# Gate projection of both SwiGLU blocks moved to a seven-product 2×2 block scheme, interleaved with the up and down projections, with the PSUM tags regrouped

A Trainium2 kernel in Tile, reviewed for correctness before it was run.

## The reference

~~~python
import jax, jax.numpy as jnp
from jax import lax
import numpy as np
D_MODEL = 2048
BATCH = 1
SEQ = 256
DEPTH = 1
GRID_W = 64
PLE_DIM = 256
D_ATTN = D_MODEL // 2
D_CONV = D_MODEL - D_ATTN
N_HEADS = 8
HEAD_DIM = D_ATTN // N_HEADS
N_CONV_GROUPS = 8
CONV_W = 3
WIN_ROWS_MAX = 8
WIN_COLS = 16
D_FF = 5632
RMS_EPS = 1e-6
D_IN = 3 * D_ATTN + 3 * D_CONV
kernel_name = 'hybrid_natten_shortconv_macaron_block'
def _rmsnorm(x, g):
    x32 = x.astype(jnp.float32)
    y = x32 * lax.rsqrt(jnp.mean(x32 * x32, axis=-1, keepdims=True) + RMS_EPS)
    return (y * g.astype(jnp.float32)).astype(x.dtype)
def _group_rmsnorm(x, g, n_groups):
    b, s, c = x.shape
    xg = x.reshape(b, s, n_groups, c // n_groups).astype(jnp.float32)
    y = xg * lax.rsqrt(jnp.mean(xg * xg, axis=-1, keepdims=True) + RMS_EPS)
    return (y.reshape(b, s, c) * g.astype(jnp.float32)).astype(x.dtype)
def _swiglu(x, wg, wu, wd):
    return (jax.nn.silu(x @ wg) * (x @ wu)) @ wd
def _neighbourhood_attention(q, k, v, rpb):
    b, s, h, dh = q.shape
    rows = s // GRID_W
    kr = min(WIN_ROWS_MAX, rows)
    r = jnp.arange(rows)
    row_start = jnp.clip(r - kr // 2, 0, rows - kr)
    row_idx = row_start[:, None] + jnp.arange(kr)[None, :]
    c = jnp.arange(GRID_W)
    col_start = jnp.clip(c - WIN_COLS // 2, 0, GRID_W - WIN_COLS)
    in_win = (c[None, :] >= col_start[:, None]) & (c[None, :] < col_start[:, None] + WIN_COLS)
    qg = q.reshape(b, rows, GRID_W, h, dh)
    kg = k.reshape(b, rows, GRID_W, h, dh)[:, row_idx]
    vg = v.reshape(b, rows, GRID_W, h, dh)[:, row_idx]
    scores = jnp.einsum('brqhd,brkwhd->bhrqkw', qg, kg).astype(jnp.float32) * (dh ** -0.5)
    rel_r = row_idx - r[:, None]
    rel_c = jnp.clip(c[None, :] - c[:, None], -(WIN_COLS - 1), WIN_COLS - 1)
    bias = rpb[:, rel_r[:, None, :, None] + (WIN_ROWS_MAX - 1),
               rel_c[None, :, None, :] + (WIN_COLS - 1)]
    scores = scores + bias.astype(jnp.float32)[None]
    scores = jnp.where(in_win[:, None, :], scores, -1e30)
    probs = jax.nn.softmax(scores, axis=(-2, -1))
    out = jnp.einsum('bhrqkw,brkwhd->brqhd', probs.astype(v.dtype), vg)
    return out.reshape(b, s, h * dh)
def _short_conv(u, w, bias):
    s = u.shape[1]
    pad = CONV_W // 2
    up = jnp.pad(u, ((0, 0), (pad, CONV_W - 1 - pad), (0, 0)))
    y = up[:, 0:s] * w[0]
    for j in range(1, CONV_W):
        y = y + up[:, j:j + s] * w[j]
    return y + bias
def setup_inputs(seed: int = 0) -> dict:
    key = jax.random.key(seed)
    ks = jax.random.split(key, 24)
    f32 = jnp.float32
    def nrm(k, shape, scale):
        return jax.random.normal(k, shape, f32) * scale
    def gain(k, shape):
        return 1.0 + 0.02 * jax.random.normal(k, shape, f32)
    L, D = DEPTH, D_MODEL
    return {
        'x': nrm(ks[0], (BATCH, SEQ, D), 1.0),
        'p': nrm(ks[1], (DEPTH, BATCH, SEQ, PLE_DIM), 1.0),
        'ffn1_norm': gain(ks[2], (L, D)),
        'ffn1_wg': nrm(ks[3], (L, D, D_FF), D ** -0.5),
        'ffn1_wu': nrm(ks[4], (L, D, D_FF), D ** -0.5),
        'ffn1_wd': nrm(ks[5], (L, D_FF, D), D_FF ** -0.5),
        'mix_norm': gain(ks[6], (L, D)),
        'w_in': nrm(ks[7], (L, D, D_IN), D ** -0.5),
        'rpb': nrm(ks[8], (L, N_HEADS, 2 * WIN_ROWS_MAX - 1, 2 * WIN_COLS - 1), 0.1),
        'conv_w': nrm(ks[9], (L, CONV_W, D_CONV), CONV_W ** -0.5),
        'conv_b': nrm(ks[10], (L, D_CONV), 0.01),
        'attn_out_norm': gain(ks[11], (L, D_ATTN)),
        'conv_out_norm': gain(ks[12], (L, D_CONV)),
        'w_out': nrm(ks[13], (L, D_ATTN + D_CONV, D), (D_ATTN + D_CONV) ** -0.5),
        'ffn2_norm': gain(ks[14], (L, D)),
        'ffn2_wg': nrm(ks[15], (L, D, D_FF), D ** -0.5),
        'ffn2_wu': nrm(ks[16], (L, D, D_FF), D ** -0.5),
        'ffn2_wd': nrm(ks[17], (L, D_FF, D), D_FF ** -0.5),
        'ple_norm': gain(ks[18], (L, D)),
        'ple_w_gate': nrm(ks[19], (L, D, D), D ** -0.5),
        'ple_w_proj': nrm(ks[20], (L, PLE_DIM, D), PLE_DIM ** -0.5),
        'final_norm': gain(ks[21], (D,)),
    }
def reference(x, p, ffn1_norm, ffn1_wg, ffn1_wu, ffn1_wd, mix_norm, w_in, rpb, conv_w, conv_b,
              attn_out_norm, conv_out_norm, w_out, ffn2_norm, ffn2_wg, ffn2_wu, ffn2_wd,
              ple_norm, ple_w_gate, ple_w_proj, final_norm):
    b, s, _ = x.shape
    splits = [D_ATTN, 2 * D_ATTN, 3 * D_ATTN, 3 * D_ATTN + D_CONV, 3 * D_ATTN + 2 * D_CONV]
    h = x
    for i in range(DEPTH):
        h = h + 0.5 * _swiglu(_rmsnorm(h, ffn1_norm[i]), ffn1_wg[i], ffn1_wu[i], ffn1_wd[i])
        a = _rmsnorm(h, mix_norm[i])
        z = a @ w_in[i]
        q, k, v, gate_b, gate_c, u = jnp.split(z, splits, axis=-1)
        q = q.reshape(b, s, N_HEADS, HEAD_DIM)
        k = k.reshape(b, s, N_HEADS, HEAD_DIM)
        v = v.reshape(b, s, N_HEADS, HEAD_DIM)
        y_attn = _neighbourhood_attention(q, k, v, rpb[i])
        y_conv = gate_b * _short_conv(gate_c * u, conv_w[i], conv_b[i])
        mixed = jnp.concatenate([
            _group_rmsnorm(y_attn, attn_out_norm[i], N_HEADS),
            _group_rmsnorm(y_conv, conv_out_norm[i], N_CONV_GROUPS)], axis=-1)
        h = h + mixed @ w_out[i]
        h = h + 0.5 * _swiglu(_rmsnorm(h, ffn2_norm[i]), ffn2_wg[i], ffn2_wu[i], ffn2_wd[i])
        g = jax.nn.sigmoid(_rmsnorm(h, ple_norm[i]) @ ple_w_gate[i])
        h = h + g * (p[i] @ ple_w_proj[i])
    return _rmsnorm(h, final_norm)
_first_inputs = setup_inputs
def setup_inputs(seed=0):
    import zlib
    import numpy as np
    out = dict(_first_inputs(seed))
    spreads = {}
    factors = {'ffn1_norm': 5.02,
     'conv_b': 8.0,
     'attn_out_norm': 5.999,
     'conv_out_norm': 5.987,
     'ffn2_norm': 8.0,
     'ple_norm': 8.0,
     'final_norm': 2.763}
    for name, (base, spread) in spreads.items():
        noise = np.random.default_rng([zlib.crc32(name.encode()), seed]).standard_normal(out[name].shape)
        drawn = base * np.exp(spread * noise) if base else spread * noise
        out[name] = __import__('jax').numpy.asarray(drawn.astype(out[name].dtype))
    for name, factor in factors.items():
        out[name] = (out[name] * factor).astype(out[name].dtype)
    return out
_narrow_inputs = setup_inputs
def setup_inputs(seed=0):
    out = dict(_narrow_inputs(seed))
    wider = {'attn_out_norm': 5.97,
     'conv_out_norm': 5.98,
     'ple_norm': 12.0,
     'ple_w_gate': 3.52,
     'final_norm': 3.11}
    for name, times in wider.items():
        mean = out[name].mean()
        out[name] = (mean + times * (out[name] - mean)).astype(out[name].dtype)
    return out
_drawn_inputs = setup_inputs
def setup_inputs(seed=0):
    import zlib
    import numpy as np
    out = dict(_drawn_inputs(seed))
    spreads = {}
    factors = {}
    for name, (base, spread) in spreads.items():
        noise = np.random.default_rng([zlib.crc32(name.encode()), seed]).standard_normal(out[name].shape)
        drawn = base * np.exp(spread * noise) if base else spread * noise
        out[name] = __import__('jax').numpy.asarray(drawn.astype(out[name].dtype))
    for name, factor in factors.items():
        out[name] = (out[name] * factor).astype(out[name].dtype)
    return out
~~~

## The kernel before

This version passed the check below.

~~~python
from collections import deque
from contextlib import ExitStack
from functools import partial
import concourse.bass as bass
import concourse.tile as tile
from concourse import mybir
from concourse.masks import make_identity
from concourse._compat import with_exitstack
F32 = mybir.dt.float32
F32R = mybir.dt.float32r
BF16 = mybir.dt.bfloat16
AF = mybir.ActivationFunctionType
ALU = mybir.AluOpType
AX = mybir.AxisListType
PSUM = bass.MemoryType.PSUM
P = 128
D = 2048
DFF = 5632
KT = D // P
NC = D // 512
SEQ = 256
EPS = 1e-6
SCALE = 128.0 ** -0.5
NWARM = 9
COL = dict(ffn1=0, mix=16, ffn2=32, ple=48, attn=64, conv=72, cb=80, cw=88)
NCOL = 112
@with_exitstack
def block_kernel(ctx, tc, x, xT, pT, cols, fin, bias, mask,
                 wg1, wu1, wd1, win, wout, wg2, wu2, wd2, wpg, wpp, out):
    nc = tc.nc
    cpool = ctx.enter_context(tc.tile_pool(name="const", bufs=1))
    wpool = ctx.enter_context(tc.tile_pool(name="weights", bufs=1))
    work = ctx.enter_context(tc.tile_pool(name="work", bufs=2))
    small = ctx.enter_context(tc.tile_pool(name="small", bufs=4))
    psum = ctx.enter_context(tc.tile_pool(name="psum", bufs=4, space=PSUM))
    def act(out, in_, func=AF.Copy, **kw):
        nc.scalar.activation(out=out, in_=in_, func=func, **kw)
    stt = nc.vector.scalar_tensor_tensor
    tt = nc.vector.tensor_tensor
    def f(ap):
        return ap.bitcast(F32)
    col = cpool.tile([P, NCOL], F32, name="col")
    nc.sync.dma_start(out=col, in_=cols)
    ident = cpool.tile([P, P], F32, name="ident")
    make_identity(nc, ident)
    warm = cpool.tile([P, 1], F32, name="warm")
    nc.gpsimd.memset(warm, 1.0)
    act(warm, warm, AF.Silu)
    warm2 = work.tile([P, 512], BF16, tag="junk", name="warm2", bufs=1)
    nc.vector.memset(warm2, 0.0)
    wps = psum.tile([P, 512], F32, tag="tr", name="warm_ps")
    for i in range(NWARM):
        nc.tensor.matmul(wps, lhsT=warm2[:, 0:P], rhs=warm2, start=i == 0, stop=i == NWARM - 1)
    mhalf = cpool.tile([P, 8], F32, name="mhalf")
    nc.gpsimd.memset(mhalf, -0.5)
    h = [cpool.tile([P, D], F32, name=f"h{t}") for t in range(2)]
    aTh = [cpool.tile([P, 4, SEQ], F32R, name=f"aTh{c}") for c in range(4)]
    aTl = [cpool.tile([P, 4, SEQ], F32R, name=f"aTl{c}") for c in range(4)]
    def tr_ps(name):
        return psum.tile([P, 512], F32, tag="tr", name=name)
    def big(j, name):
        return (work.tile([P, 4, SEQ], F32R, tag=f"gh{j}", name=name + "h", bufs=1),
                work.tile([P, 4, SEQ], F32R, tag=f"gl{j}", name=name + "l", bufs=1))
    def wk(name):
        return work.tile([P, 512], F32, tag="wk", name=name, bufs=WK)
    WK = 9
    def fetch(src, name):
        raw = wpool.tile([P, 2048], F32, tag="raw", name=f"raw_{name}", bufs=4)
        nc.sync.dma_start(out=raw, in_=src)
        return raw
    def split(raw, o, name, parts=1):
        hi = wpool.tile([P, 1024], F32R, tag="whi", name=f"whi_{name}", bufs=5)
        lo = wpool.tile([P, 1024], F32R, tag="wlo", name=f"wlo_{name}", bufs=5)
        n = 1024 // parts
        for i in range(parts):
            sl = slice(i * n, (i + 1) * n)
            rsl = slice(o + i * n, o + (i + 1) * n)
            act(hi[:, sl], raw[:, rsl])
            tt(out=lo[:, sl], in0=raw[:, rsl], in1=f(hi[:, sl]), op=ALU.subtract)
        return hi, lo
    def mm3(ps, xh, xl, wh, wl, first, last):
        nc.tensor.matmul(ps, lhsT=xh, rhs=wh, start=first, stop=False)
        nc.tensor.matmul(ps, lhsT=xh, rhs=wl, start=False, stop=False)
        nc.tensor.matmul(ps, lhsT=xl, rhs=wh, start=False, stop=last)
    queue = deque()
    def pump(n=1):
        for _ in range(min(n, len(queue))):
            queue.popleft()()
    def unit(w, n, name, lhs, flush_at=None, starting=False, hook=None):
        ps = [psum.tile([P, 512], F32, tag="mm", name=f"{name}_{t}") for t in range(2)]
        ng = 4 if flush_at is not None else len(lhs)
        for g in range(ng):
            if g == flush_at:
                pump(len(queue))
            if starting:
                raw = wpool.tile([P, 2048], F32, tag="raw", name=f"raw_{name}_{g}", bufs=4)
                m = 1 if g == 0 else 2
                for i in range(0, 4, m):
                    load_xT(g, i, m)
                    isl = slice(i * 512, (i + m) * 512)
                    nc.sync.dma_start(out=raw[:, isl], in_=w[n, g][:, isl])
            else:
                raw = fetch(w[n, g], f"{name}_{g}")
                if hook is not None:
                    hook(g)
            xh, xl = lhs[g]
            for s in range(2):
                hi, lo = split(raw, s * 1024, f"{name}_{g}_{s}", 2 if starting else 1)
                for j in range(2):
                    k = s * 2 + j
                    kk = g * 4 + k
                    for t in range(2):
                        tsl = slice(t * P, (t + 1) * P)
                        mm3(ps[t], xh[:, k, tsl], xl[:, k, tsl],
                            hi[:, j * 512:(j + 1) * 512], lo[:, j * 512:(j + 1) * 512],
                            kk == 0, kk == ng * 4 - 1)
                pump()
        return ps
    aT = list(zip(aTh, aTl))
    def split_ps(ps, hi, lo):
        act(hi, ps)
        tt(out=lo, in0=ps, in1=f(hi), op=ALU.subtract)
    stats = {}
    nslot = {}
    def square_stat(which, i, t, o=None, n=512):
        if o is None:
            o = i * 512
        if (which, t) not in stats:
            stats[which, t] = small.tile([P, 5], F32, tag=f"ss{t}", name=f"ss_{which}_{t}", bufs=2)
            nslot[which, t] = 0
        nslot[which, t] += 1
        junk = work.tile([P, 512], F32, tag="junk", name=f"junk_{which}_{i}_{t}", bufs=1)
        act(junk[:, 0:n], h[t][:, o:o + n], AF.Square, accum_out=stats[which, t][:, i:i + 1])
    def rstd_of(which, only=None):
        nm = f"{which}_{only}"
        tsel = (0, 1) if only is None else (only,)
        n = len(tsel)
        s = small.tile([P, n], F32, tag="sm", name=f"sm_{nm}")
        for i, t in enumerate(tsel):
            nc.vector.tensor_reduce(out=s[:, i:i + 1], in_=stats[which, t][:, 0:nslot[which, t]],
                                    op=ALU.add, axis=AX.X)
        s2 = small.tile([P, n], F32, tag="sm2", name=f"sm2_{nm}")
        nc.vector.tensor_scalar(out=s2, in0=s, scalar1=1.0 / D, scalar2=EPS,
                                op0=ALU.mult, op1=ALU.add)
        r = small.tile([P, n], F32, tag="rstd", name=f"rstd_{nm}", bufs=4)
        nc.gpsimd.tensor_tensor(out=r, in0=s2, in1=mhalf[:, 0:n], op=ALU.pow)
        return r
    def next_aT(which, c, p):
        ps = tr_ps(f"trh_{which}_{c}_{p}")
        for kk in range(2):
            k = p * 2 + kk
            for t in range(2):
                nc.tensor.transpose(ps[:, kk * 256 + t * P:kk * 256 + (t + 1) * P],
                                    h[t][:, c * 512 + k * P:c * 512 + (k + 1) * P], ident)
        for kk in range(2):
            k = p * 2 + kk
            g = col[:, COL[which] + c * 4 + k:COL[which] + c * 4 + k + 1]
            act(aTh[c][:, k, :], ps[:, kk * 256:(kk + 1) * 256], scale=g)
            stt(out=aTl[c][:, k, :], in0=ps[:, kk * 256:(kk + 1) * 256], scalar=g,
                in1=f(aTh[c][:, k, :]), op0=ALU.mult, op1=ALU.subtract)
    def finish_chunk(which, c):
        for p in range(2):
            queue.append(partial(next_aT, which, c, p))
        for t in range(2):
            square_stat(which, c, t)
    xraw = {}
    def load_xT(c, k0, n):
        if c not in xraw:
            xraw[c] = work.tile([P, 4, SEQ], F32, tag="y", name=f"xT_{c}", bufs=2)
        raw = xraw[c]
        nc.sync.dma_start(out=raw[:, k0:k0 + n, :],
                          in_=xT[c].rearrange("p (k s) -> p k s", k=4)[:, k0:k0 + n, :])
        for k in range(k0, k0 + n):
            g = col[:, c * 4 + k:c * 4 + k + 1]
            act(aTh[c][:, k, :], raw[:, k, :], scale=g)
            stt(out=aTl[c][:, k, :], in0=raw[:, k, :], scalar=g, in1=f(aTh[c][:, k, :]),
                op0=ALU.mult, op1=ALU.subtract)
    def load_x(g):
        if g in (1, 2):
            t = g - 1
            nc.sync.dma_start(out=h[t], in_=x[t * P:(t + 1) * P, :])
            for c in range(4):
                square_stat("ffn1", c, t)
    def transpose_pair(z, p, name):
        ps = tr_ps(f"{name}_{p}")
        for kk in range(2):
            for t in range(2):
                nc.tensor.transpose(ps[:, kk * 256 + t * P:kk * 256 + (t + 1) * P],
                                    z[t][:, (p * 2 + kk) * P:(p * 2 + kk + 1) * P], ident)
        return ps.rearrange("p (k s) -> p k s", k=2)
    def pair_major(z, p, name, dst):
        hi, lo = dst
        tp = transpose_pair(z, p, name)
        split_ps(tp, hi[:, 2 * p:2 * p + 2, :], lo[:, 2 * p:2 * p + 2, :])
    def swiglu(nm, nxt, wg, wu, wd, first):
        rstd = None
        chunk = 0
        for third, cnt in enumerate((4, 4, 3)):
            gs = []
            for j in range(cnt):
                fc = chunk + j
                pg = unit(wg, fc, f"{nm}g{fc}", aT, starting=first and fc == 0)
                if first and fc == 0:
                    pu = unit(wu, fc, f"{nm}u{fc}", aT, hook=load_x)
                if rstd is None:
                    rstd = rstd_of(nm)
                sg = []
                for t in range(2):
                    s = wk(f"{nm}sg{fc}_{t}")
                    act(s, pg[t], AF.Silu, scale=rstd[:, t:t + 1])
                    sg.append(s)
                if not (first and fc == 0):
                    pu = unit(wu, fc, f"{nm}u{fc}", aT)
                gt = []
                for t in range(2):
                    g = wk(f"{nm}gt{fc}_{t}")
                    stt(out=g, in0=pu[t], scalar=rstd[:, t:t + 1], in1=sg[t],
                        op0=ALU.mult, op1=ALU.mult)
                    gt.append(g)
                dst = big(j, f"{nm}g{fc}")
                for p in range(2):
                    queue.append(partial(pair_major, gt, p, f"{nm}gT{fc}", dst))
                gs.append(dst)
            last = third == 2
            wdt = wd[:, chunk:chunk + cnt]
            chunk += cnt
            for c in range(4):
                po = unit(wdt, c, f"{nm}d{third}_{c}", gs)
                for t in range(2):
                    hs = h[t][:, c * 512:(c + 1) * 512]
                    stt(out=hs, in0=po[t], scalar=0.5, in1=hs, op0=ALU.mult, op1=ALU.add)
                if last:
                    finish_chunk(nxt, c)
    swiglu("ffn1", "mix", wg1, wu1, wd1, True)
    rstd = rstd_of("mix")
    def evict_scaled(ps, name):
        z = []
        for t in range(2):
            zt = wk(f"{name}_{t}")
            act(zt, ps[t], scale=rstd[:, t:t + 1])
            z.append(zt)
        return z
    def group_norm(y, gcol, j, slot, name):
        yn = [None, None]
        def normalise(t):
            ps = tr_ps(f"yt_{name}_{t}")
            ss = small.tile([P, 4], F32, tag="gs", name=f"gs_{name}_{t}")
            for g in range(4):
                gsl = slice(g * P, (g + 1) * P)
                nc.tensor.transpose(ps[:, gsl], y[:, g, t * P:(t + 1) * P], ident)
            junk = work.tile([P, 512], F32, tag="junk", name=f"gj_{name}_{t}", bufs=1)
            for g in range(4):
                gsl = slice(g * P, (g + 1) * P)
                act(junk[:, gsl], ps[:, gsl], AF.Square, accum_out=ss[:, g:g + 1])
            s2 = small.tile([P, 4], F32, tag="gs2", name=f"gs2_{name}_{t}")
            nc.vector.tensor_scalar(out=s2, in0=ss, scalar1=1.0 / 128, scalar2=EPS,
                                    op0=ALU.mult, op1=ALU.add)
            r = small.tile([P, 4], F32, tag="gr", name=f"gr_{name}_{t}")
            nc.gpsimd.tensor_tensor(out=r, in0=s2, in1=mhalf[:, 0:4], op=ALU.pow)
            yn[t] = wk(f"yn_{name}_{t}")
            tt(out=yn[t].rearrange("p (g c) -> p g c", g=4),
               in0=ps.rearrange("p (g c) -> p g c", g=4),
               in1=r.unsqueeze(2).broadcast_to([P, 4, P]), op=ALU.mult)
        def gained(p):
            if p == 0:
                mixed[slot] = big(j, f"m_{name}")
            mh, ml = mixed[slot]
            tp = transpose_pair(yn, p, f"yn_{name}")
            for i in range(2):
                k = p * 2 + i
                g = col[:, gcol + k:gcol + k + 1]
                act(mh[:, k, :], tp[:, i, :], scale=g)
                stt(out=ml[:, k, :], in0=tp[:, i, :], scalar=g, in1=f(mh[:, k, :]),
                    op0=ALU.mult, op1=ALU.subtract)
        def both():
            normalise(0)
            normalise(1)
        return [both, lambda: None, partial(gained, 0), partial(gained, 1)]
    msk = cpool.tile([P, 64], F32, name="msk")
    nc.sync.dma_start(out=msk, in_=mask)
    mixed = [None] * 4
    def head_major(z, j, name, dst):
        def step(p):
            if p == 0:
                dst.append(big(j, name))
            pair_major(z, p, f"{name}T", dst[0])
        queue.append(partial(step, 0))
        queue.append(partial(step, 1))
    def attention(c):
        qd, kd = [], []
        head_major(evict_scaled(unit(win, c, f"q{c}", aT), f"q{c}"), 2, f"q{c}", qd)
        head_major(evict_scaled(unit(win, 2 + c, f"k{c}", aT), f"k{c}"), 3, f"k{c}", kd)
        prob = {}
        ots = {}
        phl = {}
        y = work.tile([P, 4, SEQ], F32, tag="y", name=f"ya{c}", bufs=2)
        def scores(pr, t):
            nm = f"{c}_{pr}_{t}"
            (qh, ql), (kh, kl) = qd[0], kd[0]
            bm = work.tile([P, 512], F32, tag="bm", name=f"bm_{nm}", bufs=2)
            nc.sync.dma_start(out=bm, in_=bias[t, c * 2 + pr])
            nc.gpsimd.tensor_tensor(out=bm.rearrange("p (a b) -> p a b", b=64),
                                    in0=bm.rearrange("p (a b) -> p a b", b=64),
                                    in1=msk.unsqueeze(1).broadcast_to([P, 8, 64]),
                                    op=ALU.add)
            ps = tr_ps(f"s_{nm}")
            for i in range(2):
                hd = pr * 2 + i
                tsl = slice(t * P, (t + 1) * P)
                mm3(ps[:, i * 256:(i + 1) * 256], qh[:, hd, tsl], ql[:, hd, tsl],
                    kh[:, hd, :], kl[:, hd, :], True, True)
            s = wk(f"sc_{nm}")
            stt(out=s, in0=ps, scalar=SCALE, in1=bm, op0=ALU.mult, op1=ALU.add)
            mx = small.tile([P, 2], F32, tag="mx", name=f"mx_{nm}")
            nc.vector.tensor_reduce(out=mx, in_=s.rearrange("p (a b) -> p a b", a=2),
                                    op=ALU.max, axis=AX.X, negate=True)
            z = small.tile([P, 2], F32, tag="z", name=f"z_{nm}")
            for i in range(2):
                act(s[:, i * 256:(i + 1) * 256], s[:, i * 256:(i + 1) * 256], AF.Exp,
                    bias=mx[:, i:i + 1], accum_out=z[:, i:i + 1])
            rz = small.tile([P, 2], F32, tag="rz", name=f"rz_{nm}")
            nc.vector.reciprocal(out=rz, in_=z)
            for i in range(2):
                nc.vector.tensor_scalar_mul(s[:, i * 256:(i + 1) * 256],
                                            s[:, i * 256:(i + 1) * 256], rz[:, i:i + 1])
            prob[pr, t] = s
        def probT(hd):
            pr, i = hd // 2, hd % 2
            ps = tr_ps(f"pT_{c}_{hd}")
            for kt in range(2):
                for t in range(2):
                    nc.tensor.transpose(ps[:, kt * 256 + t * P:kt * 256 + (t + 1) * P],
                                        prob[pr, t][:, i * 256 + kt * P:i * 256 + (kt + 1) * P],
                                        ident)
            ph = work.tile([P, 512], F32R, tag="ph", name=f"ph_{c}_{hd}", bufs=2)
            pl = work.tile([P, 512], F32R, tag="pl", name=f"pl_{c}_{hd}", bufs=2)
            split_ps(ps, ph, pl)
            phl[hd] = ph, pl
        def attend(hd):
            pr, i = hd // 2, hd % 2
            if i == 0:
                ots[pr] = tr_ps(f"ot_{c}_{pr}")
            ot = ots[pr]
            ph, pl = phl[hd]
            for kt in range(2):
                ksl = slice(kt * 256, (kt + 1) * 256)
                hsl = slice(hd * P, (hd + 1) * P)
                mm3(ot[:, i * 256:(i + 1) * 256], vh[:, kt, hsl], vl[:, kt, hsl],
                    ph[:, ksl], pl[:, ksl], kt == 0, kt == 1)
            if i == 1:
                act(y[:, 2 * pr:2 * pr + 2, :], ot.rearrange("p (k s) -> p k s", k=2))
        queue.extend(partial(scores, pr, t) for pr in range(2) for t in range(2))
        pv = unit(win, 4 + c, f"v{c}", aT)
        vh = work.tile([P, 2, 512], F32R, tag="vh", name=f"vh{c}", bufs=1)
        vl = work.tile([P, 2, 512], F32R, tag="vl", name=f"vl{c}", bufs=1)
        for t in range(2):
            act(vh[:, t, :], pv[t], scale=rstd[:, t:t + 1])
            stt(out=vl[:, t, :], in0=pv[t], scalar=rstd[:, t:t + 1], in1=f(vh[:, t, :]),
                op0=ALU.mult, op1=ALU.subtract)
        queue.append(partial(probT, 0))
        for hd in range(3):
            queue.append(partial(probT, hd + 1))
            queue.append(partial(attend, hd))
        queue.append(partial(attend, 3))
        queue.extend(group_norm(y, COL["attn"] + c * 4, c, c, f"a{c}"))
    def conv(c):
        zc = evict_scaled(unit(win, 8 + c, f"c{c}", aT), f"c{c}")
        pu = unit(win, 10 + c, f"u{c}", aT)
        for t in range(2):
            stt(out=zc[t], in0=pu[t], scalar=rstd[:, t:t + 1], in1=zc[t],
                op0=ALU.mult, op1=ALU.mult)
        y = work.tile([P, 4, SEQ], F32, tag="y", name=f"yc{c}", bufs=2)
        def w(j, g):
            o = COL["cw"] + j * 8 + c * 4 + g
            return col[:, o:o + 1]
        def taps(p):
            tp = transpose_pair(zc, p, f"cu{c}")
            for i in range(2):
                g = p * 2 + i
                act(y[:, g, :], tp[:, i, :], AF.Identity, scale=w(1, g),
                    bias=col[:, COL["cb"] + c * 4 + g:COL["cb"] + c * 4 + g + 1])
                stt(out=y[:, g, 1:], in0=tp[:, i, 0:SEQ - 1], scalar=w(0, g), in1=y[:, g, 1:],
                    op0=ALU.mult, op1=ALU.add)
                stt(out=y[:, g, 0:SEQ - 1], in0=tp[:, i, 1:], scalar=w(2, g),
                    in1=y[:, g, 0:SEQ - 1], op0=ALU.mult, op1=ALU.add)
        def gate(p):
            tp = transpose_pair(zb, p, f"zb{c}")
            tt(out=y[:, 2 * p:2 * p + 2, :], in0=tp, in1=y[:, 2 * p:2 * p + 2, :], op=ALU.mult)
        queue.extend(partial(taps, p) for p in range(2))
        zb = evict_scaled(unit(win, 6 + c, f"b{c}", aT), f"b{c}")
        queue.append(lambda: (gate(0), gate(1)))
        queue.extend(group_norm(y, COL["conv"] + c * 4, 2 + c, 2 + c, f"c{c}"))
    attention(0)
    attention(1)
    conv(0)
    conv(1)
    for c in range(4):
        po = unit(wout, c, f"o{c}", mixed, flush_at=3 if c == 0 else 4)
        for t in range(2):
            hs = h[t][:, c * 512:(c + 1) * 512]
            tt(out=hs, in0=po[t], in1=hs, op=ALU.add)
        finish_chunk("ffn2", c)
    swiglu("ffn2", "ple", wg2, wu2, wd2, False)
    rstd = rstd_of("ple")
    praw = wk("praw").rearrange("p (k s) -> p k s", k=2)
    nc.sync.dma_start(out=praw, in_=pT.rearrange("p (k s) -> p k s", k=2))
    pTh = work.tile([P, 512], F32R, tag="ph", name="pTh", bufs=2).rearrange("p (k s) -> p k s", k=2)
    pTl = work.tile([P, 512], F32R, tag="pl", name="pTl", bufs=2).rearrange("p (k s) -> p k s", k=2)
    act(pTh, praw)
    tt(out=pTl, in0=praw, in1=f(pTh), op=ALU.subtract)
    gfin = [work.tile([P, 1024], F32, tag=f"gl{i}", name=f"gfin{i}", bufs=1) for i in range(2)]
    for i in range(2):
        nc.sync.dma_start(out=gfin[i], in_=fin[i].broadcast_to([P, 1024]))
    hgt = [work.tile([P, 1024], F32, tag=f"gh{i}", name=f"hg{i}", bufs=1) for i in range(4)]
    hg = [[hgt[t * 2 + c // 2][:, (c % 2) * 512:(c % 2 + 1) * 512] for c in range(4)]
          for t in range(2)]
    def ple_sig(t, i, n, pgate):
        s = wk(f"sig{i}_{t}")[:, 0:n]
        act(s, pgate, AF.Sigmoid, scale=rstd[:, t:t + 1])
        return s
    def ple_add(t, i, o, n, s, proj):
        tt(out=s, in0=s, in1=proj, op=ALU.mult)
        hs = h[t][:, o:o + n]
        tt(out=hs, in0=hs, in1=s, op=ALU.add)
        square_stat("fin", i, t, o, n)
    for c in range(4):
        if c % 2 == 0:
            raw = fetch(wpp[c // 2], f"pp{c}")
        hi, lo = split(raw, (c % 2) * 1024, f"pp{c}")
        pp = [psum.tile([P, 512], F32, tag="tr", name=f"pp{c}_{t}") for t in range(2)]
        for j in range(2):
            for t in range(2):
                tsl = slice(t * P, (t + 1) * P)
                mm3(pp[t], pTh[:, j, tsl], pTl[:, j, tsl], hi[:, j * 512:(j + 1) * 512],
                    lo[:, j * 512:(j + 1) * 512], j == 0, j == 1)
        pr = []
        for t in range(2):
            w_ = wk(f"prj{c}_{t}")
            act(w_, pp[t])
            pr.append(w_)
        if c < 3:
            pg = unit(wpg, c, f"pg{c}", aT)
            for t in range(2):
                ple_add(t, c, c * 512, 512, ple_sig(t, c, 512, pg[t]), pr[t])
                nc.gpsimd.tensor_tensor(out=hg[t][c], in0=h[t][:, c * 512:(c + 1) * 512],
                                        in1=gfin[c // 2][:, (c % 2) * 512:(c % 2 + 1) * 512],
                                        op=ALU.mult)
    pg = [psum.tile([P, 512], F32, tag="mm", name=f"pg3_{t}") for t in range(2)]
    pgb = tr_ps("pg3_b")
    late = []
    for g in range(4):
        raw = fetch(wpg[3, g], f"pg3_{g}")
        xh, xl = aT[g]
        for s in range(2):
            hi, lo = split(raw, s * 1024, f"pg3_{g}_{s}")
            for j in range(2):
                k = s * 2 + j
                ops = (xh[:, k], xl[:, k], hi[:, j * 512:(j + 1) * 512],
                       lo[:, j * 512:(j + 1) * 512], g * 4 + k)
                late.append(ops)
        if g == 1:
            for t in range(2):
                for a, b, c_, d, kk in late:
                    tsl = slice(t * P, (t + 1) * P)
                    if t == 0:
                        mm3(pg[0], a[:, tsl], b[:, tsl], c_, d, kk == 0, False)
                    else:
                        mm3(pg[1][:, 0:256], a[:, tsl], b[:, tsl], c_[:, 0:256], d[:, 0:256],
                            kk == 0, False)
                        mm3(pgb[:, 0:256], a[:, tsl], b[:, tsl], c_[:, 256:], d[:, 256:],
                            kk == 0, False)
            late = []
    for a, b, c_, d, kk in late:
        mm3(pg[0], a[:, 0:P], b[:, 0:P], c_, d, False, kk == 15)
    for o, dst in ((0, pg[1]), (256, pgb)):
        for a, b, c_, d, kk in late:
            mm3(dst[:, 0:256], a[:, P:], b[:, P:], c_[:, o:o + 256], d[:, o:o + 256],
                False, kk == 15)
    def finish(t):
        r = rstd_of("fin", t)
        for c in range(3):
            if c == 1:
                nc.vector.tensor_scalar_mul(hg[t][c], hg[t][c], r)
            else:
                act(hg[t][c], hg[t][c], scale=r)
            nc.sync.dma_start(out=out[t * P:(t + 1) * P, c * 512:(c + 1) * 512], in_=hg[t][c])
        stt(out=hg[t][3], in0=h[t][:, 1536:], scalar=r, in1=gfin[1][:, 512:],
            op0=ALU.mult, op1=ALU.mult)
        nc.sync.dma_start(out=out[t * P:(t + 1) * P, 1536:], in_=hg[t][3])
    ple_add(0, 3, 1536, 512, ple_sig(0, 3, 512, pg[0]), pr[0])
    sa = ple_sig(1, 3, 256, pg[1][:, 0:256])
    sb = ple_sig(1, 4, 256, pgb[:, 0:256])
    ple_add(1, 3, 1536, 256, sa, pr[1][:, 0:256])
    ple_add(1, 4, 1792, 256, sb, pr[1][:, 256:])
    finish(0)
    finish(1)
def kernel(x, p, ffn1_norm, ffn1_wg, ffn1_wu, ffn1_wd, mix_norm, w_in, rpb, conv_w, conv_b,
           attn_out_norm, conv_out_norm, w_out, ffn2_norm, ffn2_wg, ffn2_wu, ffn2_wd,
           ple_norm, ple_w_gate, ple_w_proj, final_norm):
    import numpy as np
    import concourse.bacc as bacc
    from concourse.bass_utils import run_bass_kernel_spmd
    def tiles(w):
        w = np.asarray(w)[0]
        k, n = w.shape
        return np.ascontiguousarray(
            w.reshape(k // 512, 4, P, n // 512, 512).transpose(3, 0, 2, 1, 4)
        ).reshape(n // 512, k // 512, P, 2048)
    def kmajor(a):
        a = np.asarray(a)
        c = a.shape[1] // 512
        return np.ascontiguousarray(
            a.T.reshape(c, 4, P, SEQ).transpose(0, 2, 1, 3)).reshape(c, P, 4 * SEQ)
    def colv(v):
        return np.asarray(v).reshape(-1, P).T
    x2 = np.asarray(x)[0]
    p2 = np.asarray(p)[0, 0]
    cols = np.ascontiguousarray(np.concatenate(
        [colv(ffn1_norm[0]), colv(mix_norm[0]), colv(ffn2_norm[0]), colv(ple_norm[0]),
         colv(attn_out_norm[0]), colv(conv_out_norm[0]), colv(conv_b[0]),
         colv(conv_w[0][0]), colv(conv_w[0][1]), colv(conv_w[0][2])], axis=1))
    s = np.arange(SEQ)
    row, cc = s // 64, s % 64
    rr = row[None, :] - row[:, None] + 7
    rc = np.clip(cc[None, :] - cc[:, None], -15, 15) + 15
    tab = np.asarray(rpb)[0][:, rr, rc]
    tab = np.ascontiguousarray(
        tab.reshape(4, 2, 2, P, SEQ).transpose(2, 0, 3, 1, 4)).reshape(2, 4, P, 512)
    c64 = np.arange(64)
    st = np.clip(c64 - 8, 0, 48)
    inwin = (c64[None, :] >= st[:, None]) & (c64[None, :] < st[:, None] + 16)
    msk = np.where(inwin, np.float32(0.0), np.float32(-1e30)).astype(np.float32)
    msk = np.ascontiguousarray(np.concatenate([msk, msk], axis=0))
    pw = np.ascontiguousarray(
        np.asarray(ple_w_proj)[0].reshape(2, P, 2, 2, 512).transpose(2, 1, 3, 0, 4)
    ).reshape(2, P, 2048)
    arrays = {
        "x": np.ascontiguousarray(x2),
        "xT": kmajor(x2),
        "pT": np.ascontiguousarray(p2.T.reshape(2, P, SEQ).transpose(1, 0, 2)).reshape(P, 512),
        "cols": cols,
        "fin": np.ascontiguousarray(np.asarray(final_norm).reshape(2, 1, 1024)),
        "bias": tab,
        "mask": msk,
        "wg1": tiles(ffn1_wg), "wu1": tiles(ffn1_wu), "wd1": tiles(ffn1_wd),
        "win": tiles(w_in), "wout": tiles(w_out),
        "wg2": tiles(ffn2_wg), "wu2": tiles(ffn2_wu), "wd2": tiles(ffn2_wd),
        "wpg": tiles(ple_w_gate), "wpp": pw,
    }
    nc = bacc.Bacc("TRN2", target_bir_lowering=False, num_devices=1)
    args = [nc.dram_tensor(f"in_{n}", a.shape, mybir.dt.from_np(a.dtype),
                           kind="ExternalInput").ap() for n, a in arrays.items()]
    args.append(nc.dram_tensor("out_0", (SEQ, D), F32, kind="ExternalOutput").ap())
    with tile.TileContext(nc) as tc:
        block_kernel(tc, *args)
    r = run_bass_kernel_spmd(nc, [{f"in_{n}": a for n, a in arrays.items()}], core_ids=[0])
    return r.results[0]["out_0"].reshape(1, SEQ, D)
~~~

## The change

The gate matmul of each feed-forward block now takes ten of its eleven 512-column chunks in pairs and forms each pair with seven block products instead of eight (Winograd's form of Strassen). Activation combinations are built once per block in `factors`, weight combinations in `Pair.prep`, and results are recombined in `half` and `whole`. `pieces` turns a matmul unit into a generator, so `combine` can interleave the next pair's products with the current pair's up and down projections. PSUM becomes four tags of two banks, which the rest of the kernel alternates over when no pair is running.

~~~diff
--- before.py
+++ after.py
@@ -25,15 +25,15 @@
 COL = dict(ffn1=0, mix=16, ffn2=32, ple=48, attn=64, conv=72, cb=80, cw=88)
 NCOL = 112
 @with_exitstack
 def block_kernel(ctx, tc, x, xT, pT, cols, fin, bias, mask,
-                 wg1, wu1, wd1, win, wout, wg2, wu2, wd2, wpg, wpp, out):
+                 wg1, ws1, wu1, wd1, win, wout, wg2, ws2, wu2, wd2, wpg, wpp, out):
     nc = tc.nc
     cpool = ctx.enter_context(tc.tile_pool(name="const", bufs=1))
     wpool = ctx.enter_context(tc.tile_pool(name="weights", bufs=1))
     work = ctx.enter_context(tc.tile_pool(name="work", bufs=2))
     small = ctx.enter_context(tc.tile_pool(name="small", bufs=4))
-    psum = ctx.enter_context(tc.tile_pool(name="psum", bufs=4, space=PSUM))
+    psum = ctx.enter_context(tc.tile_pool(name="psum", bufs=2, space=PSUM))
     def act(out, in_, func=AF.Copy, **kw):
         nc.scalar.activation(out=out, in_=in_, func=func, **kw)
     stt = nc.vector.scalar_tensor_tensor
     tt = nc.vector.tensor_tensor
@@ -55,16 +55,23 @@
     nc.gpsimd.memset(mhalf, -0.5)
     h = [cpool.tile([P, D], F32, name=f"h{t}") for t in range(2)]
     aTh = [cpool.tile([P, 4, SEQ], F32R, name=f"aTh{c}") for c in range(4)]
     aTl = [cpool.tile([P, 4, SEQ], F32R, name=f"aTl{c}") for c in range(4)]
+    banks = dict(wide=True, unit=0, tr=0)
     def tr_ps(name):
-        return psum.tile([P, 512], F32, tag="tr", name=name)
+        banks["tr"] += 1
+        tag = "pb" if banks["wide"] and banks["tr"] % 2 else "tr"
+        return psum.tile([P, 512], F32, tag=tag, name=name)
+    def unit_ps(name):
+        banks["unit"] += 1
+        tag = "pa" if banks["wide"] and banks["unit"] % 2 else "mm"
+        return [psum.tile([P, 512], F32, tag=tag, name=f"{name}_{t}") for t in range(2)]
     def big(j, name):
         return (work.tile([P, 4, SEQ], F32R, tag=f"gh{j}", name=name + "h", bufs=1),
                 work.tile([P, 4, SEQ], F32R, tag=f"gl{j}", name=name + "l", bufs=1))
     def wk(name):
         return work.tile([P, 512], F32, tag="wk", name=name, bufs=WK)
-    WK = 9
+    WK = 10
     def fetch(src, name):
         raw = wpool.tile([P, 2048], F32, tag="raw", name=f"raw_{name}", bufs=4)
         nc.sync.dma_start(out=raw, in_=src)
         return raw
@@ -85,10 +92,10 @@
     queue = deque()
     def pump(n=1):
         for _ in range(min(n, len(queue))):
             queue.popleft()()
-    def unit(w, n, name, lhs, flush_at=None, starting=False, hook=None):
-        ps = [psum.tile([P, 512], F32, tag="mm", name=f"{name}_{t}") for t in range(2)]
+    def pieces(w, n, name, lhs, flush_at=None, starting=False, hook=None):
+        ps = unit_ps(name)
         ng = 4 if flush_at is not None else len(lhs)
         for g in range(ng):
             if g == flush_at:
                 pump(len(queue))
@@ -114,9 +121,17 @@
                         mm3(ps[t], xh[:, k, tsl], xl[:, k, tsl],
                             hi[:, j * 512:(j + 1) * 512], lo[:, j * 512:(j + 1) * 512],
                             kk == 0, kk == ng * 4 - 1)
                 pump()
+                yield
         return ps
+    def unit(*a, **kw):
+        g = pieces(*a, **kw)
+        while True:
+            try:
+                next(g)
+            except StopIteration as e:
+                return e.value
     aT = list(zip(aTh, aTl))
     def split_ps(ps, hi, lo):
         act(hi, ps)
         tt(out=lo, in0=ps, in1=f(hi), op=ALU.subtract)
@@ -191,48 +206,185 @@
     def pair_major(z, p, name, dst):
         hi, lo = dst
         tp = transpose_pair(z, p, name)
         split_ps(tp, hi[:, 2 * p:2 * p + 2, :], lo[:, 2 * p:2 * p + 2, :])
-    def swiglu(nm, nxt, wg, wu, wd, first):
-        rstd = None
-        chunk = 0
-        for third, cnt in enumerate((4, 4, 3)):
-            gs = []
-            for j in range(cnt):
-                fc = chunk + j
-                pg = unit(wg, fc, f"{nm}g{fc}", aT, starting=first and fc == 0)
-                if first and fc == 0:
-                    pu = unit(wu, fc, f"{nm}u{fc}", aT, hook=load_x)
-                if rstd is None:
-                    rstd = rstd_of(nm)
-                sg = []
+    SF = []
+    def factors(nm, c):
+        if c == 0:
+            del SF[:]
+        tags = (("gh2", "gl2"), ("gh3", "gl3"), ("vh", "vl"), ("y", "y"))[c]
+        sh, sl = [work.tile([P, 4, 2, P], F32R, tag=tags[i], name=f"{nm}s{'hl'[i]}{c}",
+                            bufs=2 if tags[i] == "y" else 1) for i in range(2)]
+        SF.append((sh, sl))
+        tmp = wpool.tile([P, 2048], F32, tag="raw", name=f"{nm}sraw{c}", bufs=4)
+        a = tmp[:, 0:1024]
+        tt(out=a, in0=f(aTh[c].rearrange("p k s -> p (k s)")),
+           in1=f(aTl[c].rearrange("p k s -> p (k s)")), op=ALU.add)
+        a = a.rearrange("p (k e t s) -> p k e t s", k=2, e=2, t=2)
+        v = tmp[:, 1024:].rearrange("p (i k s) -> p i k s", i=4, k=2)
+        tt(out=v[:, 0], in0=a[:, :, 0, 1], in1=a[:, :, 1, 1], op=ALU.subtract)
+        tt(out=v[:, 2], in0=a[:, :, 0, 1], in1=a[:, :, 0, 0], op=ALU.subtract)
+        tt(out=v[:, 1], in0=a[:, :, 1, 1], in1=v[:, 2], op=ALU.subtract)
+        tt(out=v[:, 3], in0=a[:, :, 1, 0], in1=v[:, 1], op=ALU.subtract)
+        act(sh, v)
+        tt(out=sl, in0=v, in1=f(sh), op=ALU.subtract)
+    def aux(i, k):
+        c, j = k // 2, k % 2
+        return SF[c][0][:, i - 1, j, :], SF[c][1][:, i - 1, j, :]
+    def quad(r, o, k):
+        c, j = k // 2, (k % 2) * 2 + o
+        return aTh[c][:, j, r * P:(r + 1) * P], aTl[c][:, j, r * P:(r + 1) * P]
+    class Pair:
+        def __init__(self, nm, w, i, rstd):
+            self.nm, self.w, self.i, self.rstd = f"{nm}s{i}", w, i, rstd
+            self.raws = {}
+        def prep(self, n):
+            tags = (n,) if n < 8 else (8 + 2 * (n - 8), 9 + 2 * (n - 8))
+            for m in tags:
+                raw = wpool.tile([P, 2048], F32, tag="raw", name=f"raw_{self.nm}_{m}", bufs=4)
+                src = self.w[self.i, m % 8]
+                sl = [raw[:, j * 512:(j + 1) * 512] for j in range(4)]
+                if m < 8:
+                    nc.sync.dma_start(out=raw, in_=src)
+                    tt(out=sl[0], in0=sl[0], in1=sl[3], op=ALU.add)
+                    tt(out=sl[2], in0=sl[0], in1=sl[2], op=ALU.add)
+                    tt(out=sl[3], in0=sl[2], in1=sl[1], op=ALU.add)
+                else:
+                    nc.sync.dma_start(out=sl[0], in_=src[:, 0:512])
+                    nc.sync.dma_start(out=raw[:, 1024:], in_=src[:, 1024:])
+                    tt(out=sl[0], in0=sl[0], in1=sl[2], op=ALU.add)
+                self.raws[m] = raw
+        def mm(self, q, x, w, k):
+            xh, xl = x
+            mm3(self.q[q], xh, xl, w[0], w[1], k == 0, k == 7)
+        def step(self, n):
+            if n < 8:
+                if n == 0:
+                    self.q = {q: psum.tile([P, 512], F32, tag=tag, name=f"{self.nm}q{q}")
+                              for q, tag in ((7, "pa"), (2, "pa"), (6, "pb"), (4, "pb"))}
+                raw = self.raws.pop(n)
+                u = [split(raw, h_ * 1024, f"{self.nm}_{n}_{h_}") for h_ in range(2)]
+                for q, x, h_, j in ((7, aux(3, n), 0, 0), (2, quad(0, 1, n), 0, 1),
+                                    (6, aux(2, n), 1, 0), (4, quad(1, 1, n), 1, 1)):
+                    self.mm(q, x, [z[:, j * 512:(j + 1) * 512] for z in u[h_]], n)
+                return
+            if n == 8:
+                self.q = {q: psum.tile([P, 512], F32, tag=tag, name=f"{self.nm}q{q}")
+                          for q, tag in ((1, "pa"), (5, "pa"), (3, "pb"))}
+            k0 = 2 * (n - 8)
+            ra, rb = self.raws.pop(8 + k0), self.raws.pop(9 + k0)
+            th = wpool.tile([P, 1024], F32R, tag="whi", name=f"whi_{self.nm}_{n}t", bufs=5)
+            tl = wpool.tile([P, 1024], F32R, tag="wlo", name=f"wlo_{self.nm}_{n}t", bufs=5)
+            us = []
+            for d, r in enumerate((ra, rb)):
+                us.append(split(r, 1024, f"{self.nm}_{n}_{d}"))
+                sl = slice(d * 512, (d + 1) * 512)
+                act(th[:, sl], r[:, 0:512])
+                tt(out=tl[:, sl], in0=r[:, 0:512], in1=f(th[:, sl]), op=ALU.subtract)
+            for d in range(2):
+                k = k0 + d
+                u = [[z[:, j * 512:(j + 1) * 512] for z in us[d]] for j in range(2)]
+                sl = slice(d * 512, (d + 1) * 512)
+                self.mm(1, quad(0, 0, k), u[0], k)
+                self.mm(3, aux(4, k), u[1], k)
+                self.mm(5, aux(1, k), (th[:, sl], tl[:, sl]), k)
+        def half(self):
+            q = self.q
+            self.c = [wk(f"{self.nm}c{i}") for i in range(4)]
+            c11, c12, c21, c22 = self.c
+            act(c12, q[6])
+            act(c11, q[2])
+            tt(out=c22, in0=q[7], in1=c12, op=ALU.add)
+            tt(out=c21, in0=q[4], in1=c22, op=ALU.subtract)
+        def whole(self):
+            q = self.q
+            c11, c12, c21, c22 = self.c
+            x = wk(f"{self.nm}x")
+            act(x, q[1])
+            tt(out=c11, in0=c11, in1=x, op=ALU.add)
+            tt(out=c21, in0=c21, in1=x, op=ALU.add)
+            tt(out=x, in0=q[5], in1=x, op=ALU.subtract)
+            tt(out=c22, in0=c22, in1=x, op=ALU.add)
+            tt(out=c12, in0=c12, in1=x, op=ALU.add)
+            tt(out=c12, in0=q[3], in1=c12, op=ALU.add)
+            for i, z in enumerate(self.c):
+                act(z, z, AF.Silu, scale=self.rstd[:, i // 2:i // 2 + 1])
+    def swiglu(nm, nxt, wg, ws, wu, wd, first):
+        pend = []
+        gate = {}
+        def combine(u, pr, sched):
+            banks["wide"] = pr is None
+            if pr is None:
+                while pend:
+                    pend.pop()()
+                for _ in u:
+                    pass
+                return
+            pr.prep(0)
+            for n, cnt in enumerate(sched):
+                for i in range(cnt):
+                    next(u, None)
+                    while pend:
+                        pend.pop()()
+                pr.step(n)
+                if n + 1 < len(sched):
+                    pr.prep(n + 1)
+                if n == 7:
+                    pend.append(pr.half)
+                if n == 11:
+                    pend.append(pr.whole)
+            for _ in u:
+                assert False
+        def up(fc, g, j):
+            pu = yield from pieces(wu, fc, f"{nm}u{fc}", aT,
+                                   hook=load_x if first and fc == 0 else None)
+            if fc == 0:
+                gate["rstd"] = rstd_of(nm)
                 for t in range(2):
-                    s = wk(f"{nm}sg{fc}_{t}")
-                    act(s, pg[t], AF.Silu, scale=rstd[:, t:t + 1])
-                    sg.append(s)
-                if not (first and fc == 0):
-                    pu = unit(wu, fc, f"{nm}u{fc}", aT)
-                gt = []
-                for t in range(2):
-                    g = wk(f"{nm}gt{fc}_{t}")
-                    stt(out=g, in0=pu[t], scalar=rstd[:, t:t + 1], in1=sg[t],
-                        op0=ALU.mult, op1=ALU.mult)
-                    gt.append(g)
-                dst = big(j, f"{nm}g{fc}")
-                for p in range(2):
-                    queue.append(partial(pair_major, gt, p, f"{nm}gT{fc}", dst))
-                gs.append(dst)
-            last = third == 2
-            wdt = wd[:, chunk:chunk + cnt]
-            chunk += cnt
+                    act(g[t], gate["pg"][t], AF.Silu, scale=gate["rstd"][:, t:t + 1])
+            for t in range(2):
+                stt(out=g[t], in0=pu[t], scalar=gate["rstd"][:, t:t + 1], in1=g[t],
+                    op0=ALU.mult, op1=ALU.mult)
+            dst = big(j, f"{nm}g{fc}")
+            for p in range(2):
+                queue.append(partial(pair_major, g, p, f"{nm}gT{fc}", dst))
+            return dst
+        def down(c0, gs, last):
             for c in range(4):
-                po = unit(wdt, c, f"{nm}d{third}_{c}", gs)
+                po = yield from pieces(wd[:, c0:c0 + len(gs)], c, f"{nm}d{c0}_{c}", gs)
                 for t in range(2):
                     hs = h[t][:, c * 512:(c + 1) * 512]
                     stt(out=hs, in0=po[t], scalar=0.5, in1=hs, op0=ALU.mult, op1=ALU.add)
                 if last:
                     finish_chunk(nxt, c)
-    swiglu("ffn1", "mix", wg1, wu1, wd1, True)
+        def opening():
+            g = [wk(f"{nm}sg0_{t}") for t in range(2)]
+            dst = yield from up(0, g, 0)
+            yield
+            pump(len(queue))
+            yield
+            yield from down(0, [dst], False)
+        def period(i, pr):
+            gs = []
+            for j in range(2):
+                gs.append((yield from up(1 + 2 * i + j, [pr.c[j], pr.c[2 + j]], j)))
+            yield from down(1 + 2 * i, gs, i == 4)
+        banks["wide"] = True
+        gate["pg"] = unit(wg, 0, f"{nm}g0", aT, starting=first)
+        banks["wide"] = False
+        u = opening()
+        for c in range(4):
+            next(u)
+            factors(nm, c)
+        pr = Pair(nm, ws, 0, None)
+        combine(u, pr, [1] * 8 + [2, 1, 1, 2])
+        pr.rstd = gate["rstd"]
+        for i in range(5):
+            nx = Pair(nm, ws, i + 1, gate["rstd"]) if i < 4 else None
+            combine(period(i, pr), nx, [2] * 8 + [4] * 4)
+            pr = nx
+        banks["wide"] = True
+    swiglu("ffn1", "mix", wg1, ws1, wu1, wd1, True)
     rstd = rstd_of("mix")
     def evict_scaled(ps, name):
         z = []
         for t in range(2):
@@ -399,9 +551,9 @@
         for t in range(2):
             hs = h[t][:, c * 512:(c + 1) * 512]
             tt(out=hs, in0=po[t], in1=hs, op=ALU.add)
         finish_chunk("ffn2", c)
-    swiglu("ffn2", "ple", wg2, wu2, wd2, False)
+    swiglu("ffn2", "ple", wg2, ws2, wu2, wd2, False)
     rstd = rstd_of("ple")
     praw = wk("praw").rearrange("p (k s) -> p k s", k=2)
     nc.sync.dma_start(out=praw, in_=pT.rearrange("p (k s) -> p k s", k=2))
     pTh = work.tile([P, 512], F32R, tag="ph", name="pTh", bufs=2).rearrange("p (k s) -> p k s", k=2)
@@ -426,9 +578,9 @@
     for c in range(4):
         if c % 2 == 0:
             raw = fetch(wpp[c // 2], f"pp{c}")
         hi, lo = split(raw, (c % 2) * 1024, f"pp{c}")
-        pp = [psum.tile([P, 512], F32, tag="tr", name=f"pp{c}_{t}") for t in range(2)]
+        pp = [tr_ps(f"pp{c}_{t}") for t in range(2)]
         for j in range(2):
             for t in range(2):
                 tsl = slice(t * P, (t + 1) * P)
                 mm3(pp[t], pTh[:, j, tsl], pTl[:, j, tsl], hi[:, j * 512:(j + 1) * 512],
@@ -444,9 +596,9 @@
                 ple_add(t, c, c * 512, 512, ple_sig(t, c, 512, pg[t]), pr[t])
                 nc.gpsimd.tensor_tensor(out=hg[t][c], in0=h[t][:, c * 512:(c + 1) * 512],
                                         in1=gfin[c // 2][:, (c % 2) * 512:(c % 2 + 1) * 512],
                                         op=ALU.mult)
-    pg = [psum.tile([P, 512], F32, tag="mm", name=f"pg3_{t}") for t in range(2)]
+    pg = unit_ps("pg3")
     pgb = tr_ps("pg3_b")
     late = []
     for g in range(4):
         raw = fetch(wpg[3, g], f"pg3_{g}")
@@ -505,8 +657,13 @@
         k, n = w.shape
         return np.ascontiguousarray(
             w.reshape(k // 512, 4, P, n // 512, 512).transpose(3, 0, 2, 1, 4)
         ).reshape(n // 512, k // 512, P, 2048)
+    def quads(w):
+        w = np.asarray(w)[0][:, 512:]
+        return np.ascontiguousarray(
+            w.reshape(8, 2, P, 5, 2, 512)[:, (0, 1, 0, 1), :, :, (1, 0, 0, 1)]
+            .transpose(3, 1, 2, 0, 4)).reshape(5, 8, P, 2048)
     def kmajor(a):
         a = np.asarray(a)
         c = a.shape[1] // 512
         return np.ascontiguousarray(
@@ -541,11 +698,11 @@
         "cols": cols,
         "fin": np.ascontiguousarray(np.asarray(final_norm).reshape(2, 1, 1024)),
         "bias": tab,
         "mask": msk,
-        "wg1": tiles(ffn1_wg), "wu1": tiles(ffn1_wu), "wd1": tiles(ffn1_wd),
+        "wg1": tiles(ffn1_wg[:, :, :512]), "ws1": quads(ffn1_wg), "wu1": tiles(ffn1_wu), "wd1": tiles(ffn1_wd),
         "win": tiles(w_in), "wout": tiles(w_out),
-        "wg2": tiles(ffn2_wg), "wu2": tiles(ffn2_wu), "wd2": tiles(ffn2_wd),
+        "wg2": tiles(ffn2_wg[:, :, :512]), "ws2": quads(ffn2_wg), "wu2": tiles(ffn2_wu), "wd2": tiles(ffn2_wd),
         "wpg": tiles(ple_w_gate), "wpp": pw,
     }
     nc = bacc.Bacc("TRN2", target_bir_lowering=False, num_devices=1)
     args = [nc.dram_tensor(f"in_{n}", a.shape, mybir.dt.from_np(a.dtype),
~~~

## The check

The check is the build for the chip, then a run in the instruction-level simulator with its race detector on. The run must end, and the outputs must be finite and agree with the reference within bounds. The ways it can end:

A. it passes
B. a data race: two accesses to the same memory (SBUF, PSUM or DRAM) that nothing orders, a PSUM bank conflict among them
C. a semaphore race: a wait that different increments can meet, or an increment or clear that is not ordered with a wait and can change what the wait sees
D. deadlock or hang: instructions wait on each other for ever, whether the build finds the cycle, the simulator stops, or the run times out
E. NaN or inf turns up in an output or on the way
F. wrong values: finite, but they differ from the reference by more than the check allows
G. a read of memory that was never written or still holds another tile's data, or an access out of bounds
H. the build refuses the kernel: no space, an operand or instruction that the hardware rules do not allow, or a check of the builder such as low-precision accumulation
I. the chip stops the program with an error

## The review, before the run

**Algebra.** `quads` separates its two index tuples by slices, so the picked axis comes first. After `transpose(3, 1, 2, 0, 4)` the four slots are B12, B21, B11, B22. `prep` turns them into B12+B22, B21, B11+B12+B22 and the sum of all four. For m≥8 slot 0 becomes B11+B12.

`factors` gives v0=A21−A22, v2=A21−A11, v1=A22−A21+A11, v3=A12−v1. Expanding:
- c11 = q2+q1.
- c21 = q4−q7−q6+q1 = A21B11+A22B21.
- c22 = q7+q6+q5−q1 = A21B12+A22B22.
- c12 = q6+q5−q1+q3 = A11B12+A12B22.

All four are right. `rstd[:, i // 2:i // 2 + 1]` and `[pr.c[j], pr.c[2 + j]]` match the row and column halves. Row order `kp*256+e*128+p` agrees with `quad` and `aux`.

**Trip counts.** `opening` yields 8+1+1+8=18; four go to the `factors` loop and `[1] * 8 + [2, 1, 1, 2]` takes 14. `period` yields 16+16=32, equal to `[2] * 8 + [4] * 4`. The closing `for _ in u: assert False` only runs the final eviction.

**Order of half and whole.** `half` is queued at n=7 and runs after the first `next(u)` of n=8, before `step(8)` replaces `self.q`. `whole` runs in the next `combine` before the new `step(0)`, or first in the `None` branch. `pr.rstd` is set before that.

**PSUM.** Tags pa, pb, mm and tr have two slots each, so eight banks. Each product has its own bank, with start at k=0 and stop at k=7. The Trainium skill's PSUM page allows a Vector instruction one PSUM tensor input; every `tt` in `half` and `whole` has exactly one.

**Least trusted: slots in the opening.** `gate["pg"]` holds both pa slots until `act(g[t], gate["pg"][t], AF.Silu, ...)`, traced at the ninth `next(u)`. `step(0)` wants pa at the fifth. Blocked steps hold two whi/wlo slots each out of five, so strict program order would jam. That activation needs only finished gate matmuls, `rstd_of(nm)` and the next wk slot. In ffn1 the statistics come from `load_x` at pieces 3 and 5, before `step(0)`; in ffn2 they exist already. No intervening write claims wk, sm, sm2 or rstd. It can therefore be scheduled early and no cycle closes. Unit counts are 1 at ffn1 and 53 at ffn2, both odd, so the gate takes pa both times and the up projection has mm free.

**Other slots, in code order.**
- raw: at most two prepared plus one in the unit, of 4.
- whi/wlo: at most three, of 5.
- wk: at `half`, two old plus four new, of 10.
- gh2, gl2, gh3, gl3, vh, vl, y hold `SF`; swiglu itself calls only `big(0)` and `big(1)`. The y slots follow xT_2/xT_3 or the conv tiles, all finished.
- tr/pb in attention: `ot` plus one short-lived tile, within two per tag.

**Queue.** `down` reads `gs[1]` only at g=1, after two pumps have traced its `pair_major`. A `swiglu` queues `next_aT`, which overwrites `aTh`, only in its last `down`, after all up pieces and all pair steps. The two leftover ffn2 entries are pumped in the first gate piece group, before `aT[3]` is read.

**Uninitialised reads.** For m≥8 slot 1 is not loaded. `split(r, 1024, ...)` reads 1024:2048 and `th` reads 0:512, so it is never touched.

**Space.** About 49.25+72+82+1.25=204.5 KiB per partition, against roughly 208 usable by the skill's SBUF page.

**Numerics.** Operands sum at most four blocks and keep the three-pass hi/lo split. Error should grow by a small factor over the old fp32-like level.

**Arguments.** The `arrays` order matches the new signature, including ws1 and ws2.

Chances: A 84%, B 1%, C 1%, D 6%, E 1%, F 4%, G 1%, H 2%, I 0%.

Forecast: A

## The result

The version passed the check. It also gave the right result on a Trainium2 chip.

## An earlier try

An earlier version of this change read memory that it had not written, or went out of bounds:

~~~text
RuntimeError: Attempt to read data for sbuf tensor ffn1g0h_630 (id: 113) accessed memory that's uninitialized
~~~

From that version to this one:

~~~diff
--- before.py
+++ after.py
@@ -359,6 +359,9 @@
         def opening():
             g = [wk(f"{nm}sg0_{t}") for t in range(2)]
             dst = yield from up(0, g, 0)
+            yield
+            pump(len(queue))
+            yield
             yield from down(0, [dst], False)
         def period(i, pr):
             gs = []
@@ -373,7 +376,7 @@
             next(u)
             factors(nm, c)
         pr = Pair(nm, ws, 0, None)
-        combine(u, pr, [1] * 12)
+        combine(u, pr, [1] * 8 + [2, 1, 1, 2])
         pr.rstd = gate["rstd"]
         for i in range(5):
             nx = Pair(nm, ws, i + 1, gate["rstd"]) if i < 4 else None
~~~

## Which parts matter

Each of these was run through the same check:

- the change without its part at lines 195 to 234 (from `def swiglu(nm, nxt, wg, wu, wd, first):`) of the kernel before: was refused by the build ("IndexError: index 1 for dimension 0 is out of range [0, 1) for [1, 4, 128, 2048]. Note bass does not support negative indexing. /   line 249, in block_kernel: swiglu("ffn1", "mix", wg1, wu1, wd1, True) /   line 217, in swiglu: pg = unit(wg, fc, f"{nm}g{fc}", aT, starting=first and fc == 0)")

## Why

**The opening's queue, which the earlier try settles.** `up` does not write its transposed tile. It queues two `pair_major` steps, and `pieces` pumps one step only after the matmuls of each piece, two pieces to a group. In a `period` there is slack. `gs[0]` is pumped inside the second up unit. `gs[1]` is pumped after the first two down pieces, both at g=0, and is first read at g=1.

The opening has no such slack. `yield from down(0, [dst], False)` has one group, so its first piece already reads `dst` at k=0 and 1. In the earlier try, without the pump, that read came before either `pair_major` was traced. The tool named `ffn1g0h_630` as uninitialised. `pump(len(queue))` now traces both writes before the first down matmul.

**Trip counts.** The two added yields raise the opening from 16 to 18. The `factors` loop takes four and `[1] * 8 + [2, 1, 1, 2]` takes fourteen. With the old `[1] * 12`, two yields would be left and `for _ in u: assert False` would stop the build (not run). Too long a schedule would pass unnoticed through `next(u, None)` (not run). A period yields 16+16, equal to `[2] * 8 + [4] * 4`.

**PSUM slots in the opening.** Four tags of two banks fill the eight banks. In code order the holder comes first: the gate unit's two tiles in tag pa. The waiters come next: `step(0)`, traced after the fifth `next(u)`, writes q7 and q2 in pa. The releasing read, `act(g[t], gate["pg"][t], AF.Silu, ...)`, is traced only at the ninth, after steps 0 to 3.

No cycle closes, because that read needs only the finished gate matmuls, `rstd_of(nm)` with its small-pool tiles, and a wk slot. `load_x` is hooked at the third and fifth pieces, and nothing traced between claims wk or the small tags. Tile may therefore place the read ahead of the blocked products. A wk tile first written inside steps 0 to 3 could have put the Silu output behind blocked work (not run).

**Reuse of the product banks.** `half` is queued at n=7 and runs after the first `next(u)` of n=8, before `step(8)` rebinds `self.q`. If it ran later, `q[6]` would no longer be in the dictionary (not run). `whole` belongs to the previous `Pair` object. It runs after the first `next(u)` of the next `combine`, before that pair's `step(0)`, or, when no pair follows, before `u` is advanced at all; `pr.rstd` is set by then.

**Long-lived factors.** `SF` stays in gh2, gl2, gh3, gl3, vh, vl and both y slots until the last pair step. A period calls `big` only with j of 0 and 1. A `swiglu` queues `next_aT`, which overwrites `aTh`, only in its last down, when no pair is running.

**Values.** The four weight slots are B12, B21, B11, B22. After `prep`, q7 + q6 equals A22(B11+B12+B22) − A21·B11 + A11·B11, and c21 and c22 follow from it; c11 is q2 + q1, and c12 is q6 + q5 − q1 + q3. One wrong sign in `factors` or `prep`, or another index order in `quads`, could give finite wrong values (not run). Each `tt` in `half` and `whole` has at most one PSUM input.

**The part left out.** With the old `swiglu` put back, the build stopped with the IndexError, because `wg1` now holds one 512-column chunk. This shows only that the host layout and the new `swiglu` go together.

**Not settled.** The pass shows that a slot order exists, not which one Tile chose. The error margin of the block scheme is not shown.

## On a chip

A simulator pass by itself does not settle how float32r products round on silicon, and nothing shown measures that; the reported correct result on a Trainium2 chip covers it for the inputs that were run. The PSUM page of the Trainium skill says accumulation bits persist from earlier kernels, and in the code each pair product starts with `k == 0` as its start flag, so no pair product relies on the state left behind.

## The review in hindsight

The forecast was right. The deciding step was the opening's slot analysis: the review placed the gate tiles in pa, the blocked `step(0)` and the Silu read in code order, and then listed what that read needs ("only finished gate matmuls, `rstd_of(nm)` and the next wk slot"). The yield counts and the four product identities also check out.

There is one real gap. The Queue paragraph clears the period case ("`down` reads `gs[1]` only at g=1, after two pumps have traced its `pair_major`") but never says why the opening's `down(0, [dst], False)` is safe. That unit has one group and no slack, and it is where the earlier try failed. The review counted the two extra yields in "8+1+1+8=18" without naming `pump(len(queue))` between them as the line that orders the write before the read.

The parity remark on unit counts is correct (1 and 53), but no line enforces it. The remark that "every `tt` in `half` and `whole` has exactly one" PSUM input is a slip: four in `whole` have none, though the rule of at most one holds.

## What to carry to other kernels

When the writes of a tile are deferred through a queue that the consumer itself drains, check each consumer's shortest case: the pumps between queueing and each read must cover the steps that write what it reads and whatever was queued ahead of them. A schedule that works with two groups can read an unwritten tile with one, as the earlier try did. When yields are added to a generator that a fixed schedule drives, recount both sides, and keep a check that refuses leftovers.
